# A change to a kernel

A Trainium2 kernel in Tile. Each change is traced through the code before it is run; then its result is given, and at the end why.

## The inputs

From the reference program:

~~~python
D_MODEL = 1024
BATCH = 1
SEQ = 1024
DEPTH = 1
DEC_BATCH = 8
DEC_SEQ = 1
PAST_LEN = 2048
PAGE_SIZE = 128
HEAD_DIM = 64
HEADS_PER_GROUP = 4
DIL_GROUPS = ((128, 1), (512, 4), (2048, 16))
N_ATTN_HEADS = HEADS_PER_GROUP * len(DIL_GROUPS)
QKV_W = N_ATTN_HEADS * HEAD_DIM
ATTN_OUT = HEADS_PER_GROUP * HEAD_DIM
Q_BLOCK = 128
NUM_BUCKETS = 32
MAX_DISTANCE = 2048
D_INNER = 2 * D_MODEL
SSD_HEAD_DIM = 64
SSD_HEADS = D_INNER // SSD_HEAD_DIM
SSD_GROUPS = 8
D_STATE = 128
D_CONV = 4
CONV_DIM = D_INNER + 2 * SSD_GROUPS * D_STATE
SSD_CHUNK = 128
D_FF = 4 * D_MODEL
EPS = 1e-6
N_IN = 3 * QKV_W + D_INNER + CONV_DIM + SSD_HEADS + 2 * D_MODEL
kernel_name = 'hybrid_dilated_attn_ssd_decoder_step'
~~~

The reference program's inputs, by name, type and shape:

~~~text
x_prompt: float32 [1, 1024, 1024]
x_sample: float32 [8, 1, 1024]
cache_kv_g0: float32 [1, 8, 128, 2, 4, 64]
cache_kv_g1: float32 [1, 8, 512, 2, 4, 64]
cache_kv_g2: float32 [1, 8, 2048, 2, 4, 64]
state_ssm: float32 [1, 8, 32, 64, 128]
state_conv: float32 [1, 8, 3, 4096]
c_prompt: float32 [1, 1024]
c_sample: float32 [8, 1024]
rel_bias: float32 [32, 12]
w_ada: float32 [1, 1024, 6144]
b_ada: float32 [1, 6144]
norm1_g: float32 [1, 1024]
norm2_g: float32 [1, 1024]
w_in: float32 [1, 1024, 10528]
conv_w: float32 [1, 4, 4096]
conv_b: float32 [1, 4096]
dt_bias: float32 [1, 32]
a_log: float32 [1, 32]
d_skip: float32 [1, 32]
ssd_norm_g: float32 [1, 2048]
w_o_attn: float32 [1, 256, 1024]
w_o_ssd: float32 [1, 2048, 1024]
w_out: float32 [1, 1024, 1024]
w_up: float32 [1, 1024, 4096]
w_down: float32 [1, 4096, 1024]
final_g: float32 [1024]
~~~

## The kernel

This version passes the check below. Parts that the changes do not touch are left out, as marked.

~~~python
import math
from contextlib import ExitStack
import concourse.bass as bass
import concourse.tile as tile
from concourse import mybir
F32 = mybir.dt.float32
F32R = mybir.dt.float32r
I32 = mybir.dt.int32
AF = mybir.ActivationFunctionType
OP = mybir.AluOpType
AX = mybir.AxisListType
PSUM = bass.MemoryType.PSUM
DRAM = bass.MemoryType.DRAM
D = 1024
S = 1024
NB = 8
NT = S + NB
CH = [(0, 384), (384, 384), (768, 264)]
GROUPS = [(128, 1), (512, 4), (2048, 16)]
EPS = 1e-6
CKB = (19, 10)
Q_C, K_C, V_C, Z_C, X_C, B_C, C_C, DT_C, GA_C, GS_C = (
    0, 768, 1536, 2304, 4352, 6400, 7424, 8448, 8480, 9504)
R_BADA, R_N1, R_N2, R_CB, R_SG = 0, 48, 56, 64, 96
def dap(src, offset, ap):
    return bass.AP(tensor=src.tensor, offset=src.offset + offset, ap=ap)
def trunk(tc, I, O):
    nc = tc.nc
    ctx = ExitStack()
    with ctx:
        _trunk(ctx, tc, nc, I, O)
def _trunk(ctx, tc, nc, I, O):
    V, A, P, T = nc.vector, nc.scalar, nc.gpsimd, nc.tensor
    dma = nc.sync.dma_start
    ctx.enter_context(tc.manual_schedule(engines={mybir.EngineType.PE}))
    consts = ctx.enter_context(tc.tile_pool(name="consts", bufs=1))
    dram = ctx.enter_context(tc.tile_pool(name="dram", bufs=1, space=DRAM))
    psum = ctx.enter_context(tc.tile_pool(name="psum", bufs=1, space=PSUM))
    wp = ctx.enter_context(tc.tile_pool(name="wp", bufs=1))
    hp_ = ctx.enter_context(tc.tile_pool(name="hp", bufs=1))
    def ps_mm():
        return psum.tile([128, 512], F32, name="mm", tag="mm", bufs=3)
    def ps_():
        return psum.tile([128, 512], F32, name="ps", tag="ps", bufs=5)
    def h_tiles(halo=0):
        return tuple([[hp_.tile([128, nt + (halo if ci else 0)], F32R, name=p, tag=f"{p}{ci}", bufs=8)
                       for ci, (_, nt) in enumerate(CH)] for _ in range(8)] for p in ('hh', 'hl'))
    def chs(t):
        return [t[:, t0:t0 + nt] for t0, nt in CH]
    w_in, w_ada, w_oa, w_os, w_out, w_up, w_dn = (
        I[n].rearrange("o a b -> (o a) b") for n in
        ('w_in', 'w_ada', 'w_o_attn', 'w_o_ssd', 'w_out', 'w_up', 'w_down'))
    lastw = [None]
    raws = [(wp, 3)]
    def load_raw(src, r0, kt, c0, n, pool=None, bufs=None):
        if not pool:
            raws.append(raws.pop(0))
            pool, bufs = raws[-1]
        raw = pool.tile([128, 512], F32, name="wraw", tag="wraw", bufs=bufs)
        raw = raw[:, :kt * n].rearrange("p (a b) -> p a b", a=kt)
        cols = src.shape[1]
        lastw[0] = dma(raw, dap(src, r0 * cols + c0, [[cols, 128], [128 * cols, kt], [1, n]]))
        return raw
    def load_w(src, r0, kt, c0, n, into=None, raw=None):
        if raw is None:
            raw = load_raw(src, r0, kt, c0, n)
        if into:
            hi, lo = into
        else:
            hi = wp.tile([128, 512], F32R, name="whi", tag="whi", bufs=4)
            lo = wp.tile([128, 512], F32R, name="wlo", tag="wlo", bufs=4)
        hi, lo = (x[:, :kt * n].rearrange("p (a b) -> p a b", a=kt) for x in (hi, lo))
        A.copy(hi, raw)
        P.tensor_tensor(lo, raw, hi, op=OP.subtract)
        return hi, lo
    class Dense:
        def __init__(self, src, r0, c0, n, x, evac, pre=None, halo=0, nk=None):
            self.a = (src, r0, c0, n, x, evac, pre)
            self.halo = halo
            self.units = self.raw = None
            self.nk = nk or (len(x[0]) if isinstance(x, tuple) else 8)
        def fetch(self, kt=4):
            if self.raw is None:
                src, r0, c0, n, x, *_ = self.a
                nk = self.nk
                self.kt = kt
                self.raw = [load_raw(src, r0 + 128 * k, min(kt, nk - k), c0, n) for k in range(0, nk, kt)]
        def load(self, into=None, kt=4):
            if self.units is None:
                self.fetch(kt)
                src, r0, c0, n, *_ = self.a
                self.units = [None] * self.nk
                for i, raw in enumerate(self.raw):
                    k = i * self.kt
                    u = min(self.kt, self.nk - k)
                    hi, lo = load_w(src, 0, u, c0, n, into=into[i] if into else None, raw=raw)
                    self.units[k:k + u] = [(hi[:, i, :], lo[:, i, :]) for i in range(u)]
        def steps(self):
            src, r0, c0, n, x, evac, pre = self.a
            if pre:
                pre()
            xh, xl = x if isinstance(x, tuple) else x()
            nk = len(xh)
            for ci, (t0, nt) in enumerate(CH):
                idle = 0
                while gated[0] and live[ci // 2] >= CKB[ci // 2] - 1 and idle < 20:
                    clock[0] += 1
                    idle = 0 if pump(2) else idle + 1
                ps = ps_mm()
                m = nt + (self.halo if ci else 0)
                for k in range(nk):
                    wh, wl = self.units[k]
                    a, b = xh[k][ci], xl[k][ci]
                    T.matmul(ps[:n, :m], wh, a, start=(k == 0), stop=False)
                    T.matmul(ps[:n, :m], wh, b, start=False, stop=False)
                    T.matmul(ps[:n, :m], wl, a, start=False, stop=(k == nk - 1))
                evac(ci, t0, nt, ps)
                yield
    sides = []
    live = [0, 0]
    gated = [0]
    clock = [0]
    def rest(n):
        t = clock[0] + n
        while clock[0] < t:
            yield 'wait'
    def pump(n):
        done = 0
        while n > 0:
            for g in list(sides):
                r = next(g, 'end')
                if r == 'end':
                    sides.remove(g)
                if r != 'wait':
                    break
            else:
                return done
            n -= 1
            done += 1
        return done
    def drain():
        while sides:
            clock[0] += 1
            pump(2)
    nxt = []
    def run(jobs, pace=0.0, after=None, ahead=1):
        credit = 0.0
        jobs = list(jobs)
        for i, job in enumerate(jobs):
            job.load()
            if i + 1 < len(jobs):
                jobs[i + 1].load()
            elif after is not None:
                after.load()
            for j in jobs[i + 2:i + 1 + ahead]:
                j.fetch()
            for _ in job.steps():
                clock[0] += 1
                credit += pace
                k = int(credit)
                credit -= k
                pump(k)
    cst = consts.tile([128, 257], F32, name="cst")
    dma(cst, I['c_masks'])
    ident, tri, ones = cst[:, :128], cst[:, 128:256], cst[:, 256:]
    vecT = consts.tile([128, 112], F32, name="vecT")
    cwT = consts.tile([128, 4, 32], F32, name="cwT")
    mod = consts.tile([128, 48, 9], F32, name="mod")
    cT = consts.tile([128, 8, 9], F32, name="cT")
    A1 = consts.tile([128, 8, 9], F32, name="A1")
    dtk = consts.tile([128, 9, 32], F32, name="dtk")
    acs = consts.tile([128, 8, 32], F32, name="acs")
    dcy = consts.tile([128, 8, 32], F32, name="dcy")
    cdk = consts.tile([128, 8, 32], F32, name="cdk")
    dsel = consts.tile([128, 16, 17], F32, name="dsel")
    ysum = consts.tile([128, 8, 9], F32, name="ysum")
    att_d = dram.tile([3, 2, NT, 132], F32, name="att_d")
    xT_d = dram.tile([8, 128, NT], F32, name="xT_d")
    rep1_d = dram.tile([12, 384], F32, name="rep1_d")
    rep_d = dram.tile([12, 128, 384], F32, name="rep_d")
    qkv_d = dram.tile([3, 8, 768], F32, name="qkv_d")
    bc_d = dram.tile([8, 2, 8, 128], F32, name="bc_d")
    ac_d = dram.tile([2, 32, 1024], F32, name="ac_d")
    y_d = dram.tile([16, 128, NT], F32, name="y_d")
    tg_d = dram.tile([16, 128, NT], F32, name="tg_d")
    HALO = 4
    hx_ = h_tiles(HALO)
    hh, hl = hx_
    h_ = tuple([[t[:, HALO if ci else 0:] for ci, t in enumerate(r)] for r in x] for x in hx_)
    def rsqrt_cols(y, v, t):
        V.tensor_scalar(y.bitcast(I32), v.bitcast(I32), -0.5, 1597463007.0, op0=OP.mult, op1=OP.add)
        for _ in range(3):
            V.tensor_tensor(t, v, y, op=OP.mult)
            V.scalar_tensor_tensor(t, t, -0.5, y, op0=OP.mult, op1=OP.mult)
            V.scalar_tensor_tensor(y, t, 1.5, y, op0=OP.add, op1=OP.mult)
    class Mod:
        def __init__(self, q, pool, bufs):
            self.q, self.pool, self.bufs = q, pool, bufs
            self.r = {}
        def raw(self, k):
            if k < 8:
                r = self.r[k] = self.pool.tile([128, 2048], F32, name="wada", tag="wada", bufs=self.bufs)
                lastw[0] = dma(r, dap(w_ada, 128 * k * 6 * D + 2048 * self.q, [[6 * D, 128], [1, 2048]]))
        def steps(self, slow=False):
            for k in range(self.bufs):
                self.raw(k)
            if slow:
                yield from rest(2)
            ps = ps_() if slow else ps_mm()
            V.memset(ps, 0.0)
            if not slow:
                yield
            for k in range(8):
                for j in range(4):
                    T.matmul(ps[32 * j:32 * j + 9, :], cT[:, k, :], self.r[k][:, 512 * j:512 * (j + 1)],
                             start=(k == 0), stop=(k == 7))
                self.raw(k + self.bufs)
                if slow:
                    yield from rest(2)
                else:
                    yield
            m = self.pool.tile([128, 512], F32, name="m4", tag="m4", bufs=1)
            V.tensor_copy(m[:, :256], ps[:, :256])
            A.copy(m[:, 256:], ps[:, 256:])
            if slow:
                yield from rest(1)
            pt = ps_()
            for i in range(4):
                T.transpose(pt[:, i * 128:(i + 1) * 128], m[:, i * 128:(i + 1) * 128], ident)
            f0 = 16 * self.q
            V.tensor_tensor(mod[:, f0:f0 + 16, :].rearrange("p (j i) c -> p j i c", i=4),
                            pt.rearrange("p (i j c) -> p j i c", i=4, j=4)[:, :, :, :9],
                            vecT[:, R_BADA + f0:R_BADA + f0 + 16].rearrange("p (j i) -> p j i", i=4)[:, :, :, None]
                            .to_broadcast([128, 4, 4, 9]), op=OP.add)
            yield
    def col_sums(sq):
        ps = ps_()
        for i in range(3):
            T.matmul(ps[:, i:i + 1], sq[:, i * 128:(i + 1) * 128], ones, start=True, stop=True)
        return ps[:, :3]
    def rstd_cols(sq, scale, eps, pool):
        ps = col_sums(sq)
        r = pool.tile([128, 3, 3], F32, name="rstd", tag="rstd", bufs=2)
        V.tensor_scalar(r[:, 1], ps, scale, eps, op0=OP.mult, op1=OP.add)
        rsqrt_cols(r[:, 0], r[:, 1], r[:, 2])
        return r[:, 0]
    qk_cm = [tc.tile_pool(name="qka", bufs=1), tc.tile_pool(name="qkb", bufs=1, side="right")]
    qk = [qk_cm[0].__enter__(), None]
    dr_cm = tc.tile_pool(name="dr", bufs=1)
    dr = dr_cm.__enter__()
    dtraw = dr.tile([128, NT], F32, name="dtraw")
    p0_cm = tc.tile_pool(name="p0", bufs=1)
    p0 = p0_cm.__enter__()
    px_cm = tc.tile_pool(name="px", bufs=1)
    px = px_cm.__enter__()
    WADA = 4
    def xt_tile():
        return px.tile([128, 1024], F32, name="xt", tag="xt", bufs=5)
    def xT_tile(dt=F32):
        return px.tile([128, 768 if dt == F32 else 1024], dt, name="xT", tag="xT", bufs=4)
# ... lines 261 to 264 left out
    def load_x(ci):
        for j in range(3 * ci, 3 * ci + 3):
            x = xt_tile()
            if j < 8:
                dma(x, I['x_prompt'][0, j * 128:(j + 1) * 128, :])
            else:
                dma(x[:8], I['x_sample'].rearrange("b o d -> (b o) d"))
            xt.append(x)
# ... lines 273 to 281 left out
    ss = p0.tile([128, 9], F32, name="ss")
    V.memset(ss, 1.0)
    rs = p0.tile([128, 2, 9], F32, name="rs")
# ... lines 285 to 300 left out
    def make_x(ci):
        js = range(3 * ci, 3 * ci + 3)
        t0, nt = CH[ci]
        for j in js:
            n = 128 if j < 8 else 8
            junk = xT_tile(mybir.dt.bfloat16)
            A.activation(junk[:n], xt[j][:n], AF.Square, accum_out=ss[:n, j:j + 1])
        c3 = slice(3 * ci, 3 * ci + 3)
# ... lines 309 to 323 left out
        if ci == 2:
            last = (p0.tile([128, 2048], F32, name="wada", tag="wada", bufs=WADA),
                    p0.tile([128, 512], F32, name="m4", tag="m4", bufs=1))
        for k in range(8):
            if ci < 2:
                x = p0.tile([128, nt], F32, name="xn", tag=f"xn{ci}", bufs=8)
# ... lines 330 to 361 left out
    def ck(n=384, count=0, dt=F32):
        k = int(n <= 264)
        live[k] += count
        return ckp.tile([128, (384, 264)[k]], dt, name="ck", tag=f"ck{k}", bufs=CKB[k])
    def abig():
        return at.tile([128, NT], F32, name="big", tag="big", bufs=12)
# ... lines 368 to 385 left out
    def attn_jobs(u, tiles):
# ... lines 387 to 389 left out
        for w, c in enumerate((Q_C, K_C, V_C)):
            def pre():
                while u > 1 and ats[u - 2] in sides:
                    clock[0] += 1
                    pump(2)
                tiles.append(qk[u % 2].tile([128, NT], F32, name="big", tag="big", bufs=3))
# ... lines 396 to 416 left out
    def attn_side(u, tiles):
# ... lines 418 to 423 left out
        bias = at.tile([128, 2, 256], F32, name="bias", tag="bias", bufs=2)
# ... lines 425 to 441 left out
        def tok(j):
            kout = j == 7 if g == 0 else (j % 2 == 1 if g == 1 else True)
            kv = vtok[j] = at.tile([128, 2, 128], F32, name="kv", tag="kv", bufs=5)
# ... lines 445 to 459 left out
        def scores(j):
            nk = 128 * len(kbs[j])
            b0 = 128 if (g < 2 and nk == 128) else 0
            st = sts[j] = at.tile([128, 2, 256], F32, name="st", tag="st", bufs=4)
            o = os_[j] = at.tile([128, 132], F32, name="o", tag="o", bufs=8)
            lm = o[:, 128:132]
            nm = at.tile([128, 2], F32, name="nm", tag="nm", bufs=2)
# ... lines 467 to 478 left out
        def turn(j):
            ps = ps_()
            n = len(kbs[j])
            for kb in range(n):
                for hb in range(2):
                    i = 2 * kb + hb
                    T.transpose(ps[:, i * 128:(i + 1) * 128], sts[j][:, hb, kb * 128:(kb + 1) * 128], ident)
            pt = pts[j] = at.tile([128, 4, 128], F32, name="pt", tag="pt", bufs=2)
            (A.copy if j % 2 else V.tensor_copy)(pt.rearrange("p a b -> p (a b)")[:, :256 * n], ps[:, :256 * n])
# ... lines 488 to 507 left out
        for j in range(11):
# ... lines 509 to 512 left out
            if j == 0:
                row = at.tile([8, 3, 128], F32, name="row", tag="row", bufs=1)
# ... lines 515 to 528 left out
    def decode_attn(g):
# ... lines 530 to 535 left out
        row = dc.tile([8, 3, 256], F32, name="row", tag="row", bufs=1)
        dma(row.rearrange("p k c -> p (k c)"), qkv_d[g])
        bd = dc.tile([8, 4, 129], F32, name="bd", tag="bd", bufs=1)
        dma(bd, dap(rep_d, g * 4 * 128 * 384 + 127, [[384, 8], [128 * 384, 4], [1, 129]]))
        sc = dc.tile([128, 4, 8], F32, name="sc", tag="sc", bufs=1)
        for b in range(8):
            qb = dc.tile([128, 256], F32, name="qb", tag="qb", bufs=2)
            dma(qb, dap(qkv_d, (g * 8 + b) * 768, [[0, 128], [1, 256]]))
            kc = dc.tile([128, 256], F32, name="kc", tag="kc", bufs=4)
# ... lines 545 to 550 left out
        sm = dc.tile([8, 4, 129], F32, name="sm", tag="sm", bufs=1)
        so_ = dc.tile([8, 2, 132], F32, name="so_", tag="so_", bufs=1)
        tm = dc.tile([8, 4, 64], F32, name="tm", tag="tm", bufs=1)
        tv = tm.rearrange("p h d -> p (h d)")
        sn = dc.tile([8, 8], F32, name="sn", tag="sn", bufs=1)
# ... lines 556 to 562 left out
        mx = dc.tile([8, 4], F32, name="mx8", tag="mx8", bufs=1)
# ... lines 564 to 573 left out
        pd = dc.tile([128, 8, 4], F32, name="pd", tag="pd", bufs=1)
# ... lines 575 to 577 left out
        def fetch(b):
            vcs[b] = dc.tile([128, 256], F32, name="vc", tag="kc", bufs=4)
            dma(vcs[b], dap(cache, b * off * 512 + 256, [[dil * 512, 128], [1, 256]]))
# ... lines 581 to 593 left out
        su = [dc.tile([128, 256], F32, name="su", tag="kc", bufs=4) for _ in range(2)]
        for i in range(2):
            (A.copy if i else V.tensor_copy)(su[i], pu[:, 256 * i:256 * i + 256])
        u8 = dc.tile([8, 4, 64], F32, name="u8", tag="u8", bufs=1)
# ... lines 598 to 606 left out
    def dt_side(dp):
        raw = dtraw
        four = dp.tile([128, 32], F32, name="four")
# ... lines 610 to 612 left out
        sel = dp.tile([32, 144], F32, name="sel")
        dma(sel, I['c_sel'])
        bdt = dp.tile([128, 2, 32], F32, name="bdt")
        dma(bdt[:, 0, :], dap(I['dt_bias'], 0, [[0, 128], [1, 32]]))
        dma(bdt[:, 1, :], dap(I['a_log'], 0, [[0, 128], [1, 32]]))
        r17 = dp.tile([32, 17], F32, name="r17")
# ... lines 619 to 624 left out
        x = dp.tile([128, 9, 32], F32, name="x")
# ... lines 626 to 629 left out
        u = dp.tile([128, 9, 32], F32, name="u")
        t = dp.tile([128, 9, 32], F32, name="t")
        t2 = dp.tile([128, 9, 32], F32, name="t2")
        p = dp.tile([128, 9, 32], F32, name="p")
# ... lines 634 to 660 left out
        es = dp.tile([8, 32], F32, name="es")
        A.activation(es, a[:8, 8, :], AF.Exp)
        yield from rest(1)
        for i in range(2):
            ar = dp.tile([32, 2, 512], F32, name="ar", tag="ar", bufs=1)
# ... lines 666 to 675 left out
        r16 = dp.tile([32, 16, 17], F32, name="r16")
# ... lines 677 to 687 left out
    def acc_tiles(dt=F32):
        return [accp.tile([128, NT], dt, name="acc", tag="acc", bufs=8) for _ in range(8)]
    def z_jobs(gi, tl):
        jobs = []
        for t in range(2):
            tl['z'].append([None] * 3)
            def evac(ci, t0, nt, ps, t=t):
                dst = tl['z'][t][ci] = ck(nt, 1)
                th = sa.tile([128, 384], F32, name="th", tag="th", bufs=2)
                A.activation(th[:, :nt], ps[:, :nt], AF.Tanh, scale=0.5)
                V.scalar_tensor_tensor(dst[:, :nt], th[:, :nt], 1.0, ps[:, :nt], op0=OP.add, op1=OP.mult)
                tl['nz'] += 1
            jobs.append(Dense(w_in, 0, Z_C + gi * 256 + t * 128, 128, h_, evac))
        return jobs
    def x_jobs(gi, tl):
        chans = [gi * 256, gi * 256 + 128, 2048 + gi * 128, 3072 + gi * 128]
        st = {}
        def fin():
            pt = ps_()
            for i in range(4):
                T.transpose(pt[:11, i * 128:(i + 1) * 128], st['last'][:, i, :], ident)
            for p, parts in enumerate((((chans[0], 0, 256),), ((chans[2], 0, 128), (chans[3], 128, 128)))):
                t = sa.tile([11, 256], F32, name="tail", tag="tail", bufs=2)
                A.copy(t, pt[:11, p * 256:(p + 1) * 256])
                for lo, o, n in parts:
                    dma(cpr[:, lo:lo + n], t[0:3, o:o + n])
                    dma(dap(O['conv_sample'], 2 * 4096 + lo, [[3 * 4096, 8], [1, n]]), t[3:11, o:o + n])
        tl['fin'] = fin
        jobs = []
        for i, ch in enumerate(chans):
            f = ch // 128
            tl['x'].append([None] * 3)
            def evac(ci, t0, nt, ps, i=i, f=f):
# ... lines 721 to 731 left out
                if nt > n:
                    V.scalar_tensor_tensor(acc[:, n:nt], ps[:, x0 + n:x0 + nt], w[3], cvs[:, f, :],
                                           op0=OP.mult, op1=OP.add)
                    if i == 0:
                        st['last'] = sa.tile([128, 4, 11], F32, name="last", tag="last", bufs=2)
                    A.copy(st['last'][:, i, :], ps[:, x0 + n - 3:x0 + nt])
                th = sa.tile([128, 384], F32, name="th", tag="th", bufs=2)
# ... lines 739 to 745 left out
    D_ = {}
    def ssd_sides(gi, tl):
        X, Z = tl['x'], tl['z']
        hs = slice(4 * gi, 4 * gi + 4)
        def at_(i, c):
            return X[i][c // 3][:, (c % 3) * 128:(c % 3) * 128 + 128]
        sam = slice(256, 264)
        def decode():
# ... lines 754 to 758 left out
            rb = sa.tile([11, 256], F32, name="rb", tag="tail", bufs=2)[:8].rearrange("p (k n) -> p k n", k=2)
# ... lines 760 to 765 left out
            def load(bh):
                if bh > 3:
                    return
                bc = sd.tile([128, 2, 2, 128], F32, name="bc", tag="bc", bufs=3)
                dma(bc, dap(bc_d, gi * 2048 + bh * 256, [[0, 128], [1024, 2], [128, 2], [1, 128]]))
                hs_ = []
                for t in range(2):
                    r0 = bh * 2 * 262144 + (4 * gi + 2 * t) * 8192
                    hst = sd.tile([128, 2, 128], F32, name="hst", tag="hst", bufs=6)
                    dma(hst, dap(ws, r0, [[128, 128], [262144, 2], [1, 128]]))
                    hs_.append((r0, hst))
                got[bh] = bc, hs_
# ... lines 778 to 780 left out
            for bh in range(4):
                load(bh + 2)
                bc, hs_ = got[bh]
                for t, (r0, hst) in enumerate(hs_):
                    ds = dsel[:, 2 * gi + t, :]
                    dx = sd.tile([128, 8], F32, name="dx", tag="dx", bufs=2)
                    xcol = X[t][2][:, 256 + 2 * bh:258 + 2 * bh]
                    V.tensor_tensor(dx[:, :2], xcol, ds[:, 2 * bh:2 * bh + 2], op=OP.mult)
                    for i in range(2):
                        tmp = sd.tile([128, 128], F32, name="tmp", tag="tmp", bufs=3)
# ... lines 791 to 799 left out
        A_, S_ = {}, {}
        def load(n):
            if n < 64:
                ar = D_[n] = sd.tile([128, 4, 128], F32, name="ar", tag="ar", bufs=4)
                dma(ar, dap(ac_d, 4 * (n // 8) * 1024 + n % 8 * 128, [[0, 128], [1024, 4], [1, 128]]))
        def prep(c):
            rows = D_.pop(8 * gi + c)
            ar = sd.tile([128, 4, 128], F32, name="aw", tag="aw", bufs=4)
            er = None
            if c:
                er = sd.tile([128, 2, 128], F32, name="er", tag="er", bufs=4)
# ... lines 811 to 818 left out
            xd = sd.tile([128, 4, 64], F32, name="xd", tag="xd", bufs=4)
            xw = sd.tile([128, 4, 64], F32, name="xw", tag="xw", bufs=4)
            bt = sd.tile([128, 128], F32, name="bt", tag="bt", bufs=4)
            cb = sd.tile([128, 128], F32, name="cb", tag="cb", bufs=2)
# ... lines 823 to 835 left out
        def state(c):
            ar, er, xd, xw, bt = A_[c]
            pst = ps_()
            T.matmul(pst[:, :256], bt, xw.rearrange("p h d -> p (h d)"), start=True, stop=True)
            st = S_[c] = sd.tile([128, 256], F32, name="state", tag="state", bufs=3)
            if c:
                P.tensor_tensor(st.rearrange("p (h d) -> p h d", h=4),
                                S_[c - 1].rearrange("p (h d) -> p h d", h=4),
                                cdk[:, c, hs, None].to_broadcast([128, 4, 64]), op=OP.mult)
                V.tensor_tensor(st, pst[:, :256], st, op=OP.add)
            else:
                A.copy(st, pst[:, :256])
# ... lines 848 to 867 left out
        def gate(ci):
            t0, nt = CH[ci]
            sq = sq_[ci] = [sd.tile([128, 384], F32, name="sq", tag="sq", bufs=2) for _ in range(2)]
            for t in range(2):
                P.tensor_tensor(X[t][ci][:, :nt], X[t][ci][:, :nt], Z[t][ci][:, :nt], op=OP.mult)
                dma(y_d[2 * gi + t, :, t0:t0 + nt], X[t][ci][:, :nt])
                A.activation(sq[t][:, :nt], X[t][ci][:, :nt], AF.Square)
            V.tensor_tensor(sq[0][:, :nt], sq[0][:, :nt], sq[1][:, :nt], op=OP.add)
            if nt < 384:
                V.memset(sq[0][:, nt:], 0.0)
            live[ci // 2] -= 4
        def sums(ci):
            V.tensor_copy(ysum[:, gi, 3 * ci:3 * ci + 3], col_sums(sq_[ci][0]))
        def chunks():
# ... lines 882 to 910 left out
            fin = sd.tile([128, 2, 128], F32, name="fin", tag="er", bufs=4)
# ... lines 912 to 914 left out
        def finish_():
            for ci in range(3):
                while tl['c'] < min(8, 3 * ci + 3) or tl['nz'] < 6 or (ci == 2 and not tl['dec']):
                    yield 'wait'
                yield from rest(1)
                gate(ci)
                yield from rest(2)
                sums(ci)
                yield
        return [finish_(), chunks(), decode()]
    def finish(gens):
        idle = 0
        while any(g in sides for g in gens):
            clock[0] += 1
            idle = 0 if pump(2) else idle + 1
            assert idle < 50
# ... lines 931 to 934 left out
    wdt = wp.tile([128, 512], F32, name="wdt", tag="whi", bufs=4)[:, :256].rearrange("p (k c) -> p k c", k=8)
    aj[0][0].load()
    dma(wdt, dap(w_in, DT_C, [[w_in.shape[1], 128], [128 * w_in.shape[1], 8], [1, 32]]))
    def dt_part(ci):
        t0, nt = CH[ci]
        ps = ps_mm()
        for k in range(8):
            j = k % 4
            T.matmul(ps[32 * j:32 * j + 32, :nt], wdt[:, k, :], xn[k, ci], start=(k < 4), stop=(k > 3))
        V.tensor_copy(dtraw[:, t0:t0 + nt], ps[:, :nt])
    load_x(1)
    wt = [p0.tile([128, 2048], F32R, name="wada", tag="wada", bufs=WADA) for _ in range(2)]
# ... lines 947 to 955 left out
    def first_(i):
        next(gens[i])
        clock[0] += 1
# ... lines 959 to 982 left out
    at_cm = tc.tile_pool(name="at", bufs=1, side="right")
    at = at_cm.__enter__()
    dc_cm = tc.tile_pool(name="dc", bufs=1, side="right")
    dc = dc_cm.__enter__()
    qk[1] = qk_cm[1].__enter__()
    dp_cm = tc.tile_pool(name="dt", bufs=1)
# ... lines 989 to 1001 left out
    ck_cm = tc.tile_pool(name="ck", bufs=1)
    ckp = ck_cm.__enter__()
    sa_cm = tc.tile_pool(name="sa", bufs=1)
    sa = sa_cm.__enter__()
    cvs = sa.tile([128, 32, 8], F32, name="cvs")
    def conv_side():
# ... lines 1008 to 1015 left out
        for f0 in (0, 16):
# ... lines 1017 to 1023 left out
            c, t = (sa.tile([128, 384], F32, name="th", tag="th", bufs=2)[:, :128]
# ... lines 1025 to 1041 left out
    sd_cm = tc.tile_pool(name="sd", bufs=1)
    sd = sd_cm.__enter__()
    def gate_job(i, f, pool, bufs):
        def ev(ci, t0, nt, ps):
            t = pool.tile([128, 384], F32, name="tg", tag="tg", bufs=bufs)
            A.activation(t[:, :nt], ps[:, :nt], AF.Tanh, scale=0.5)
            dma(tg_d[8 * i + f, :, t0:t0 + nt], t[:, :nt])
        return Dense(w_in, 0, (GA_C, GS_C)[i] + f * 128, 128, h_, ev)
# ... lines 1050 to 1068 left out
    gt_cm = tc.tile_pool(name="gt", bufs=1)
    gt = gt_cm.__enter__()
    GTB = 9
    def tg():
        return gt.tile([128, 384], F32, name="tg", tag="tg", bufs=GTB)
    mg_cm = tc.tile_pool(name="mg", bufs=1)
    mg = mg_cm.__enter__()
    yt_cm = tc.tile_pool(name="yt", bufs=1)
    yt = yt_cm.__enter__()
    mm_cm = tc.tile_pool(name="mgm", bufs=1)
    mgm = mm_cm.__enter__()
    A2 = A1
    V.tensor_scalar(A2, mod[:, 32:40, :], 1.0, None, op0=OP.add)
    V.tensor_tensor(A2, A2, vecT[:, R_N2:R_N2 + 8, None].to_broadcast([128, 8, 9]), op=OP.mult)
    V.tensor_scalar(mod[:, 16:24, :], mod[:, 16:24, :], 0.5, None, op0=OP.mult)
    yx = [([], []) for _ in range(4)]
    def yt_tiles():
        return tuple([chs(yt.tile([128, NT], F32R, name="yt", tag="yt", bufs=8)) for _ in range(4)]
                     for _ in range(2))
    def hl_tiles():
        return tuple([[hp_.tile([128, nt], F32R, name="yl", tag=f"hl{ci}", bufs=8)
                       for ci, (_, nt) in enumerate(CH)] for _ in range(4)] for _ in range(2))
    def ac_tiles():
        t = [chs(t) for t in acc_tiles(F32R)]
        return t[:4], t[4:]
    def yprep(q, tiles):
        for x, y in zip(yx[q], tiles()):
            x.extend(y)
        r = mg.tile([128, 3, 18], F32, name="yr", tag="yr", bufs=2)
        V.tensor_scalar(r[:, 1], ysum[:, 2 * q:2 * q + 2, :].rearrange("p g c -> p (g c)"), 1.0 / 256, 4 * EPS,
                        op0=OP.mult, op1=OP.add)
        rsqrt_cols(r[:, 0], r[:, 1], r[:, 2])
        parts = [(g, ci) for ci in range(3) for g in range(2)]
        st = {}
        def load(i):
            if i < 6:
                g, ci = parts[i]
                t0, nt = CH[ci]
                st[i] = []
                for t in range(2):
                    y = tg()
                    dma(y[:, :nt], y_d[4 * q + 2 * g + t, :, t0:t0 + nt])
                    st[i].append(y[:, :nt])
        load(0)
        load(1)
        yield from rest(1)
        for i, (g, ci) in enumerate(parts):
            nt = CH[ci][1]
            ps = ps_()
            for k in range(3):
                c = 9 * g + 3 * ci + k
                T.transpose(ps[:, k * 128:(k + 1) * 128], r[:, 0, c:c + 1].to_broadcast([128, 128]), ident)
            for t in range(2):
                y = st[i][t]
                c = R_SG + 4 * q + 2 * g + t
                V.scalar_tensor_tensor(y, y, vecT[:, c:c + 1], ps[:, :nt], op0=OP.mult, op1=OP.mult)
                hi, lo = (x[2 * g + t][ci] for x in yx[q])
                A.copy(hi, y)
                V.tensor_tensor(lo, y, hi, op=OP.subtract)
            load(i + 2)
            yield from rest(1)
    ath = [mg.tile([128, NT], F32R, name=f"ath{t}") for t in range(2)]
    atlo = [mg.tile([128, NT], F32R, name=f"atl{t}") for t in range(2)]
    at2 = tuple([chs(t) for t in x] for x in (ath, atlo))
    def merge():
        ms = {}
        def load(j):
            n = 128 if j < 8 else 8
            m = ms[j] = mgm.tile([128, 3, 2, 132], F32, name="m", tag="m", bufs=3)
            dma(m[:n].rearrange("p g t c -> p (g t) c"),
                dap(att_d, j * 128 * 132, [[132, n], [NT * 132, 6], [1, 132]]))
        def weigh(j):
            n = 128 if j < 8 else 8
            m = ms[j]
            mx = mgm.tile([128, 2, 2], F32, name="mx", tag="mx", bufs=2)
            e = mgm.tile([128, 3, 2, 2], F32, name="e", tag="e", bufs=2)
            w = mgm.tile([128, 3, 2, 2], F32, name="w", tag="w", bufs=2)
            V.tensor_tensor(mx[:n], m[:n, 0, :, 130:132], m[:n, 1, :, 130:132], op=OP.max)
            V.tensor_tensor(mx[:n], mx[:n], m[:n, 2, :, 130:132], op=OP.max)
            V.tensor_tensor(e[:n], m[:n, :, :, 130:132], mx[:n, None].to_broadcast([n, 3, 2, 2]), op=OP.subtract)
            A.activation(e[:n], e[:n], AF.Exp)
            V.tensor_tensor(w[:n], e[:n], m[:n, :, :, 128:130], op=OP.mult)
            V.tensor_tensor(mx[:n], w[:n, 0], w[:n, 1], op=OP.add)
            V.tensor_tensor(mx[:n], mx[:n], w[:n, 2], op=OP.add)
            V.reciprocal(mx[:n], mx[:n])
            V.tensor_tensor(e[:n], e[:n], mx[:n, None].to_broadcast([n, 3, 2, 2]), op=OP.mult)
            for g in range(3):
                uv = m[:n, g, :, :128].rearrange("p t (h d) -> p t h d", h=2)
                P.tensor_tensor(uv, uv, e[:n, g, :, :, None].to_broadcast([n, 2, 2, 64]), op=OP.mult)
            V.tensor_tensor(m[:n, 0, :, :128], m[:n, 0, :, :128], m[:n, 1, :, :128], op=OP.add)
            V.tensor_tensor(m[:n, 0, :, :128], m[:n, 0, :, :128], m[:n, 2, :, :128], op=OP.add)
        def turn(j):
            n = 128 if j < 8 else 8
            m = ms[j]
            ps = ps_()
            for t in range(2):
                T.transpose(ps[:, t * 128:t * 128 + n], m[:n, 0, t, :128], ident[:n, :n])
            for t in range(2):
                sl = slice(j * 128, j * 128 + n)
                A.copy(ath[t][:, sl], ps[:, t * 128:t * 128 + n])
                V.tensor_tensor(atlo[t][:, sl], ps[:, t * 128:t * 128 + n], ath[t][:, sl], op=OP.subtract)
        for j in range(12):
            if j < 9:
                load(j)
            if 1 <= j < 10:
                weigh(j - 1)
            if j >= 3:
                turn(j - 3)
            yield from rest(1)
    def os_job(q, f):
        def ev(ci, t0, nt, ps):
            if q == 0:
                A.copy(sacc[f][ci], ps[:, :nt])
            elif q == 1:
                V.tensor_tensor(sacc[f][ci], ps[:, :nt], sacc[f][ci], op=OP.add)
            else:
                t = sacc[f][ci]
                V.tensor_tensor(t, ps[:, :nt], t, op=OP.add)
                V.scalar_tensor_tensor(t, ts[f][1][ci], 1.0, t, op0=OP.add, op1=OP.mult)
        def pre():
            ts[f] = {}
            for i in (1, 0):
                ts[f][i] = []
                for t0, nt in CH:
                    g = tg()[:, :nt]
                    dma(g, tg_d[8 * i + f, :, t0:t0 + nt])
                    ts[f][i].append(g)
        if q < 2:
            return Dense(w_os, 512 * q, f * 128, 128, yx[q], ev, nk=4)
        return Dense(w_os, 1024, f * 128, 128, lambda: [yx[2][i] + yx[3][i] for i in range(2)], ev,
                     pre=pre, nk=8)
    def oa_job(f):
        def ev(ci, t0, nt, ps):
            t = ts[f][0][ci]
            V.scalar_tensor_tensor(t, t, 1.0, ps[:, :nt], op0=OP.add, op1=OP.mult)
            P.tensor_tensor(t, t, sacc[f][ci], op=OP.add)
            hi = hp_.tile([128, nt], F32R, name="hh", tag=f"hh{ci}", bufs=8)
            lo = hp_.tile([128, nt], F32R, name="hl", tag=f"hl{ci}", bufs=8)
            g_[0][f].append(hi)
            g_[1][f].append(lo)
            A.copy(hi, t)
            V.tensor_tensor(lo, t, hi, op=OP.subtract)
        return Dense(w_oa, 0, f * 128, 128, at2, ev)
    def add_gated(x, t0, nt, ps, gate):
        n = min(S, t0 + nt) - t0
        V.scalar_tensor_tensor(x[:, t0:t0 + n], ps[:, :n], gate[:, 0:1], x[:, t0:t0 + n],
                               op0=OP.mult, op1=OP.add)
        if nt > n:
            tm = consts.tile([128, 8], F32, name="gtmp", tag="gtmp", bufs=2)
            V.tensor_tensor(tm, ps[:, n:nt], gate[:, 1:9], op=OP.mult)
            V.tensor_tensor(x[:, S:], x[:, S:], tm, op=OP.add)
    def wo_job(f):
        def ev(ci, t0, nt, ps):
            add_gated(x1[f], t0, nt, ps, mod[:, 16 + f, :])
            sl = slice(t0, t0 + nt)
            if f == 0:
                A.activation(ssq[ci][:, :nt], x1[f][:, sl], AF.Square)
            else:
                sq = tg()
                A.activation(sq[:, :nt], x1[f][:, sl], AF.Square)
                V.tensor_tensor(ssq[ci][:, :nt], ssq[ci][:, :nt], sq[:, :nt], op=OP.add)
            wo_n[ci] += 1
        return Dense(w_out, 0, f * 128, 128, lambda: g_, ev)
    ts = {}
    preps = [yprep(q, x) for q, x in enumerate((yt_tiles, hl_tiles, ac_tiles, yt_tiles))]
    mgs = merge()
    sides.extend([preps[0], mgs])
    os_ = [[os_job(q, f) for f in range(8)] for q in range(3)]
    run([gate_job(*g, gt, GTB) for g in gates], after=os_[0][0], pace=3.0)
    finish([preps[0], mgs])
    mm_cm.__exit__(None, None, None)
    accp = ctx.enter_context(tc.tile_pool(name="accp", bufs=1, side="right"))
    sacc = [[hp_.tile([128, nt], F32, name="sacc", tag=f"hh{ci}", bufs=8) for ci, (_, nt) in enumerate(CH)]
            for _ in range(8)]
    sides.extend(preps[1:3])
    run(os_[0], after=os_[1][0], pace=1.0)
    finish([preps[1]])
    sides.append(preps[3])
    run(os_[1], after=os_[2][0], pace=1.0)
    finish(preps[2:])
    g_ = tuple([[] for _ in range(8)] for _ in range(2))
    wo = [wo_job(f) for f in range(8)]
    run([j for f in range(8) for j in (os_[2][f], oa_job(f))], after=wo[0])
    x1 = acc_tiles()
    for f in range(8):
        dma(x1[f], xT_d[f])
    yt_cm.__exit__(None, None, None)
    mg_cm.__exit__(None, None, None)
    wx_cm = tc.tile_pool(name="wx", bufs=1)
    wx = wx_cm.__enter__()
    n2_cm = tc.tile_pool(name="n2", bufs=1, side="right")
    n2 = n2_cm.__enter__()
    ssq = [n2.tile([128, 384], F32, name=f"ssq{i}") for i in range(3)]
    wo_n = [0, 0, 0]
    def norm2(ci):
        t0, nt = CH[ci]
        sl = slice(t0, t0 + nt)
        n = min(S, t0 + nt) - t0
        while wo_n[ci] < 8:
            yield 'wait'
        if nt < 384:
            V.memset(ssq[ci][:, nt:], 0.0)
        yield from rest(2)
        r = rstd_cols(ssq[ci], 1.0 / D, EPS, n2)
        yield from rest(1)
        ps = ps_()
        for i in range(3):
            T.transpose(ps[:, i * 128:(i + 1) * 128], r[:, i:i + 1].to_broadcast([128, 128]), ident)
        for f in range(8):
            t = n2.tile([128, 384], F32, name="ht", tag="ht", bufs=3)
            V.tensor_tensor(t[:, :nt], x1[f][:, sl], ps[:, :nt], op=OP.mult)
            A.activation(t[:, :n], t[:, :n], AF.Identity, bias=mod[:, 24 + f, 0:1], scale=A2[:, f, 0:1])
            if nt > n:
                V.tensor_tensor(t[:, n:nt], t[:, n:nt], A2[:, f, 1:9], op=OP.mult)
                V.tensor_tensor(t[:, n:nt], t[:, n:nt], mod[:, 24 + f, 1:9], op=OP.add)
            (A.copy if f % 2 else V.tensor_copy)(uh[f][ci], t[:, :nt])
            (V if f % 2 else P).tensor_tensor(ul[f][ci], t[:, :nt], uh[f][ci], op=OP.subtract)
        yield
    def run_by_chunk(jobs, pace, after=()):
        gens = [j.steps() for j in jobs]
        after = list(after)
        for ci in range(3):
            for i, g in enumerate(gens):
                next(g)
                if ci and after:
                    after.pop(0).load()
                clock[0] += 1
                pump(pace)
    def up_job(f, x, i):
        def ev(ci, t0, nt, ps):
            dh, dl = x[0][i], x[1][i]
            sl = slice(t0, t0 + nt)
            r = ml.tile([128, 384], F32, name="r", tag="r", bufs=3)
            A.activation(r[:, :nt], ps[:, :nt], AF.Relu)
            V.tensor_tensor(r[:, :nt], r[:, :nt], r[:, :nt], op=OP.mult)
            A.copy(dh[:, sl], r[:, :nt])
            V.tensor_tensor(dl[:, sl], r[:, :nt], dh[:, sl], op=OP.subtract)
        return Dense(w_up, 0, f * 128, 128, lambda: u_, ev)
    run(wo[:4], pace=1)
    u_ = h_tiles()
    uh, ul = u_
    norms = [norm2(i) for i in range(3)]
    sides.extend(norms)
    for f in range(4, 8):
        wo[f].load(into=[tuple(wx.tile([128, 512], F32R, name="wx", tag="wx", bufs=16) for _ in range(2))
                         for _ in range(2)])
    xs = [([], []) for _ in range(8)]
    ups = [[up_job(blk * 4 + i, xs[blk], i) for i in range(4)] for blk in range(8)]
    run_by_chunk(wo[4:], 4, ups[0][:2])
    while norms[0] in sides:
        clock[0] += 1
        if next(norms[0], 'end') == 'end':
            sides.remove(norms[0])
    wx_cm.__exit__(None, None, None)
    gt_cm.__exit__(None, None, None)
    ml_cm = tc.tile_pool(name="ml", bufs=1)
    ml = ml_cm.__enter__()
    raws.append((ml, 3))
    def windows():
        for k in range(2):
            with tc.issue_after(lastw[0].ins):
                dma(dap(O['conv_sample'], k * 4096, [[3 * 4096, 8], [1, 4096]]),
                    dap(I['state_conv'], (k + 1) * 4096, [[3 * 4096, 8], [1, 4096]]))
            yield from rest(1)
        for b in range(8):
            for g in range(3):
                off = GROUPS[g][0]
                for r in range(0, off - 1, 128):
                    n = min(128, off - 1 - r)
                    with tc.issue_after(lastw[0].ins):
                        dma(dap(O[f'kv_g{g}_sample'], (b * off + r) * 512, [[512, n], [1, 512]]),
                            dap(I[f'cache_kv_g{g}'], (b * off + r + 1) * 512, [[512, n], [1, 512]]))
                    yield from rest(1)
    def down_job(blk, f, x):
        def ev(ci, t0, nt, ps):
            add_gated(x1[f], t0, nt, ps, mod[:, 40 + f, :])
        return Dense(w_dn, blk * 512, f * 128, 128, x, ev)
    for blk in range(8):
        x = xs[blk]
        for i, n in enumerate(("dh", "dl")):
            x[i].extend(ml.tile([128, NT], F32R, name=n, tag=n, bufs=6) for _ in range(4))
        downs = [down_job(blk, f, tuple([chs(t) for t in y] for y in x)) for f in range(8)]
        if blk == 0:
            run_by_chunk(ups[0][:2], 4, ups[0][2:3])
            finish(norms)
            n2_cm.__exit__(None, None, None)
            sides.append(windows())
            run(ups[0][2:] + downs, pace=1, ahead=3)
        elif blk < 7:
            run(ups[blk] + downs, pace=1, ahead=3)
    with tc.tile_pool(name="fn", bufs=1) as fn:
        fgb = ml.tile([128, NT], F32R, name="dh", tag="dh", bufs=6).bitcast(F32)[:, :1024]
        jk = ml.tile([128, NT], F32R, name="dl", tag="dl", bufs=6).bitcast(F32)
        dma(fgb, dap(I['final_g'], 0, [[0, 128], [1, 1024]]))
        rows = {}
        dn = [0, 0, 0]
        def out_rows(j):
            n = 128 if j < 8 else 8
            return n, slice(j * 128, j * 128 + n)
        def turn(j, f0, f1, ps=None, c0=0):
            n, sl = out_rows(j)
            if j not in rows:
                rows[j] = fn.tile([128, 1024], F32, name="xo", tag="xo", bufs=3)
            if ps is None:
                ps = ps_()
            for k in range(f0, f1):
                T.transpose(ps[:n, c0 + (k - f0) * 128:c0 + (k - f0 + 1) * 128], x1[k][:, sl], ident)
            def evac(acc):
                w = (f1 - f0) * 128
                A.activation(jk[:n, :w], ps[:n, c0:c0 + w], AF.Square, accum_out=acc[:n])
                V.tensor_tensor(rows[j][:n, f0 * 128:f1 * 128], ps[:n, c0:c0 + w],
                                fgb[:n, f0 * 128:f1 * 128], op=OP.mult)
            return evac
        def put(j, r):
            n, sl = out_rows(j)
            o = O['y_prompt'][0, sl, :] if j < 8 else O['y_sample'].rearrange("b o d -> (b o) d")
            if j == 7:
                A.mul(rows[j][:n], rows[j][:n], r[:n])
            else:
                V.tensor_scalar(rows[j][:n], rows[j][:n], r[:n], None, op0=OP.mult)
            dma(o, rows[j][:n])
        def final(ci):
            s2 = fn.tile([128, 6, 3], F32, name="s2", tag="s2", bufs=2)
            V.memset(s2[:, :3], 1.0)
            js = range(3 * ci, 3 * ci + 3)
            for f0, f1 in ((0, 4), (4, 8)) if ci < 2 else ((0, 4), (4, 6), (6, 8)):
                while dn[ci] < f1:
                    yield 'wait'
                yield from rest(int(f1 < 8))
                p = (f0 + 1) // 3
                if ci < 2:
                    for i, j in enumerate(js):
                        turn(j, f0, f1)(s2[:, p, i:i + 1])
                        yield from rest(1)
                else:
                    ps = [ps_(), ps_()] if f0 else [None]
                    evs = [turn(j, f0, f1, ps[i // 2] if f0 else None, i % 2 * 256 if f0 else 0)
                           for i, j in enumerate(js)]
                    for i, ev in enumerate(evs):
                        ev(s2[:, p, i:i + 1])
            V.tensor_tensor(s2[:, 3], s2[:, 0], s2[:, 1], op=OP.add)
            if ci == 2:
                V.tensor_tensor(s2[:, 3], s2[:, 3], s2[:, 2], op=OP.add)
            V.tensor_scalar(s2[:, 3], s2[:, 3], 1.0 / D, EPS, op0=OP.mult, op1=OP.add)
            rsqrt_cols(s2[:, 4], s2[:, 3], s2[:, 5])
            for i, j in enumerate(js):
                put(j, s2[:, 4, i:i + 1])
            yield
        run(ups[7], after=downs[0])
        downs[1].load()
        hw = h_tiles()
        hw = [[t for f in range(8) for t in x[f][:2]] for x in hw]
        for f in range(2, 8):
            q = (2 * f - 4, 2 * f - 3)
            downs[f].load(into=[(hw[0][i], hw[1][i]) for i in q], kt=2)
        gens = [d.steps() for d in downs]
        for ci in range(3):
            sides.append(final(ci))
            for f in range(8):
                next(gens[f])
                dn[ci] += 1
                clock[0] += 1
                pump(2)
        drain()
    ml_cm.__exit__(None, None, None)
def shape_consts():
    import numpy as np
    masks = np.ones((128, 257), np.float32)
    i = np.arange(128)
    masks[:, :128] = np.eye(128)
    masks[:, 128:256] = i[:, None] <= i[None, :]
    onehot = np.zeros((33, 3, 384), np.float32)
    for g, (_, dil) in enumerate(GROUPS):
        for y in range(384):
            delta = 255 - y
            if 0 <= delta <= 128:
                dist = delta * dil
                if dist < 16:
                    b = dist
                else:
                    r = np.float32(np.log(np.float32(dist) / np.float32(16)))
                    b = 16 + int(np.float32(r / np.float32(math.log(2048 / 16))) * np.float32(16))
                    b = min(b, 31)
                onehot[b, g, y] = 1.0
            else:
                onehot[32, g, y] = 1.0
    sel = np.zeros((32, 144), np.float32)
    for h in range(32):
        sel[h, (h % 2) * 64:(h % 2) * 64 + 64] = 1.0
        sel[h, 128 + h // 2] = 1.0
    return {'c_masks': masks, 'c_onehot': onehot, 'c_sel': sel}
_INS = ['x_prompt', 'x_sample', 'cache_kv_g0', 'cache_kv_g1', 'cache_kv_g2', 'state_ssm', 'state_conv',
        'c_prompt', 'c_sample', 'rel_bias', 'w_ada', 'b_ada', 'norm1_g', 'norm2_g', 'w_in', 'conv_w',
        'conv_b', 'dt_bias', 'a_log', 'd_skip', 'ssd_norm_g', 'w_o_attn', 'w_o_ssd', 'w_out', 'w_up',
        'w_down', 'final_g']
_OUTS = {
    'y_prompt': (1, 1024, 1024), 'y_sample': (8, 1, 1024),
    'kv_g0_prompt': (1, 1, 128, 2, 4, 64), 'kv_g1_prompt': (1, 1, 512, 2, 4, 64),
    'kv_g2_prompt': (1, 1, 1024, 2, 4, 64),
    'ssm_prompt': (1, 1, 32, 64, 128), 'conv_prompt': (1, 1, 3, 4096),
    'kv_g0_sample': (1, 8, 128, 2, 4, 64), 'kv_g1_sample': (1, 8, 512, 2, 4, 64),
    'kv_g2_sample': (1, 8, 2048, 2, 4, 64),
    'ssm_sample': (1, 8, 32, 64, 128), 'conv_sample': (1, 8, 3, 4096),
}
def kernel(**inputs):
# ... lines 1474 to 1479 left out
    I = {n: nc.dram_tensor(n, a.shape, mybir.dt.from_np(a.dtype), kind="ExternalInput").ap()
         for n, a in arrays.items()}
    O = {n: nc.dram_tensor(n, s, F32, kind="ExternalOutput").ap() for n, s in _OUTS.items()}
# ... lines 1483 to 1487 left out
~~~

## The check

Each version is built for the chip and then run in the instruction-level simulator with its race detector on. The run must end, and the outputs must be finite and agree with the reference within bounds. A version can fail by a data race, a semaphore race, a deadlock, NaN or inf, wrong values, a read of memory that it has not written, or a refusal by the build. The simulator fills memory that was never written with NaN and refuses most reads of bytes that still belong to an earlier tile. Tile gives a tile its slot at its first write; tiles of one tag take their slots in the order in which the code first writes them, while other ready work may be reordered; a deadlock over slots is found when the kernel is built.

## Change 1, to the kernel above

~~~diff
--- before.py
+++ after.py
@@ -32,7 +32,7 @@
 def _trunk(ctx, tc, nc, I, O):
     V, A, P, T = nc.vector, nc.scalar, nc.gpsimd, nc.tensor
     dma = nc.sync.dma_start
-    ctx.enter_context(tc.manual_schedule(engines={mybir.EngineType.PE}))
+    ctx.enter_context(tc.manual_schedule(engines={mybir.EngineType.PE, mybir.EngineType.Activation, mybir.EngineType.DVE}))
     consts = ctx.enter_context(tc.tile_pool(name="consts", bufs=1))
     dram = ctx.enter_context(tc.tile_pool(name="dram", bufs=1, space=DRAM))
     psum = ctx.enter_context(tc.tile_pool(name="psum", bufs=1, space=PSUM))
~~~

### Trace

1. The diff has one hunk. `tc.manual_schedule(engines={...PE})` becomes `{...PE, Activation, DVE}`. It touches no buffer, bank, tag, shape or index. It changes how the ACT and DVE streams are ordered: they join PE in keeping the order in which the code issues, where ready work could overtake before. GpSimd and the DMA queue stay with the scheduler.

2. No operand, space or dependency changes, so legality, PSUM pairing and byte totals stay as they are. What can change is progress. An ACT or DVE first write that waits for a slot now holds back everything behind it on that engine. The question for each tag is whether the slot's last reader needs something issued later on the blocked engine.

3. Ordinary `run`: `whi` has bufs=4 and a job of nk=8, kt=4 takes two. Job i and job i+1 hold four. Job i+2 loads only after job i's `steps()` has been issued in full. The `A.copy(hi, raw)` of job i+2 therefore waits only on PE work whose inputs were issued earlier. Closed by `jobs[i + 1].load()` standing before `for _ in job.steps()`.

4. `tg` has GTB=9. Two `yprep` generators keep two parts of two tiles each, eight in all, and `load(i + 2)` follows the reads of part i. `os_job.pre` takes six, and the next f comes after `os_job(2, f)` and `oa_job(f)` have read them. These are in code order.

5. `dh`/`dl` have bufs=6. Each block holds four, and the previous block's downs are issued before the next block's ups. `fgb` takes one `dh` slot by DMA, leaving five for block 7's four. `jk` is first written in `final`, with four `dl` live. Nothing waits on the future here.

6. `run_by_chunk` is different: it runs chunk by chunk across jobs and loads in the middle. For `run_by_chunk(wo[4:], 4, ups[0][:2])`, the weights of wo[4:] lie in `wx`, and wo[:4] are fully issued. ups[0][0] and ups[0][1] take all four `whi` and all four `wlo` slots.

7. For `run_by_chunk(ups[0][:2], 4, ups[0][2:3])`, at ci=1, i=0, after `next(g)`, the line `if ci and after: after.pop(0).load()` runs. It issues `A.copy(hi, raw)` for ups[0][2], a fifth `whi` tile. Its slot is that of ups[0][0], whose last reads are the matmuls of chunk 2, issued four steps after chunk 1 began at the latest. Could PE reach those without ACT?

8. PSUM alone would allow it: `mm` has three slots, and after job 0's chunk 1 is evacuated, job 1 chunk 1 and job 0 chunk 2 need only two. So the outcome turns on the moving operand `u_` of chunk 2, that is `uh[k][2]`, `ul[k][2]`, written in `norm2(2)`.

9. Count the clock from the start of the wo[4:] call. With four jobs per chunk, `wo_n[2]` becomes 8 in step 12. The pump after clock 12 lets `norm2(2)` do its memset and enter `rest(2)`, target 14. ups chunk 0 takes steps 13 and 14; the pump at 14 issues `rstd_cols` and enters `rest(1)`, target 15. Step 15 is ups[0][0] chunk 1: `next(g)`, then the load of ups[0][2], and only then `clock[0] += 1` and `pump(pace)`, which issues the body of `norm2(2)`.

10. Hence on ACT the order is: Relu and copy of job 0 chunk 1, `A.copy(hi...)` for ups[0][2], then `A.activation(t[:, :n], ... AF.Identity ...)` and the odd-f `A.copy(uh[f][ci], ...)` of chunk 2. The first copy waits for the slot read by ups[0][0]'s chunk 2 matmuls. Those read `uh[k][2]`, made by the Identity activations behind that copy. The cycle is closed: ACT copy, PE chunk 2, ACT norm.

11. Could the count be moved by the gate in `steps`? It acts only with `gated[0]` set and `live` near CKB; the lines that set `gated` are left out. `gate` takes `live` down by four per chunk, and the SSD work is over here, so a full pool is not expected. Before the change ACT could take the norm work first, which broke the wait.

12. The bodies of chunks, decode, scores, values and others are partly left out, so further such waits there are not judged. A wait there would be of the same class.

13. Forecast: a slot cycle between the early `whi` copy and the chunk 2 normalisation, certain under in-order ACT and found when the kernel is built.

Verdict before the run: it deadlocks (chance of passing: 6 in 100).

### Result

The version deadlocked.

~~~text
DeadlockException: Deadlock detected!
Tile wraw_19429 (needed by I-19430, InstDMACopy from kernel.py::62) is waiting for a slot of tag 'wraw' (without tag= or offset=, a tile's tag is its name) of pool 'wp' (bufs=3); all of that tag's slots are held by wraw_19153, wraw_19316, wraw_19328.
Tile wraw_19528 (needed by I-19529, InstDMACopy from kernel.py::62) is waiting for a slot of tag 'wraw' (without tag= or offset=, a tile's tag is its name) of pool 'ml' (bufs=3); all of that tag's slots are held by wraw_19155, wraw_19318, wraw_19330.
Tile whi_19157 (needed by I-19159, InstTensorCopy from kernel.py::73) is waiting for a slot of tag 'whi' (without tag= or offset=, a tile's tag is its name) of pool 'wp' (bufs=4); all of that tag's slots are held by whi_18678, whi_18682, whi_18719, whi_18723.
If the tiles on a line above must be live at the same time, raise bufs= for their tag or give some of them another tag.
  line 1483, in kernel: with tile.TileContext(nc) as tc:
~~~

## Trying a fix

Step 7, with the order in step 10, found this fault. `whi_19157`, needed by `I-19159`, is the early load of `ups[0][2]`. The four held `whi` tiles, 18678 to 18723, are those of `ups[0][0]` and `ups[0][1]`. The two `wraw` lines are later fetches stuck behind it.

~~~diff
--- before.py
+++ after.py
@@ -1291,5 +1291,5 @@
             for i, g in enumerate(gens):
                 next(g)
-                if ci and after:
+                if ci == 2 and after:
                     after.pop(0).load()
                 clock[0] += 1
~~~

At `ci == 2` the load follows `next(g)`, so chunk 2 of `ups[0][0]`, the last reader of the wanted slots, and `norm2(2)` are already issued. The ACT copy then waits only backwards. The first call still loads both jobs, at i=0 and i=1. No size or clock count changes. The printed `dh`, `hh`, `s2` and `xo` waits afterwards also point backwards; the risk is a later wait that the deadlock hid. Chance of passing: 88 in 100.

The patched version passed the check.

The run confirms that the order is now free of slot cycles and that the outputs still agree; the patched version was not run on a chip. The patch cures the fault and keeps PE, ACT and DVE in code order. It gives up some early loading: `ups[0][2]` is fetched and copied two steps later. In the `wo[4:]` call, where the fault did not require it, both loads move four steps later.

## Why change 1 failed

The rule: on an engine kept in code order, a first write may wait only for slots whose last readers depend on nothing that the same engine issues later. It comes from two facts together: Tile gives a tile its slot at its first write, and on each engine that `manual_schedule` names, nothing issued behind that write on the same engine may pass it. Before the change ACT was scheduled freely, so the Identity activations of `norm2(2)` could be taken ahead of the waiting copy.

On a chip. The build stops while the instructions are being ordered, so no program exists and nothing reaches a chip.

The trace in hindsight. Steps 9 and 10 decided it: the count 12, 14, 15 recomputes exactly, and the load precedes that pump. Step 7's "at the latest" is a loose bound, since chunk 2 of `ups[0][0]` comes two steps after its chunk 1. Step 11 rested on left-out lines that set `gated`; the result fits its expectation. Step 12's unseen bodies held no such wait: the patched version keeps the same three engines in code order and passed. The message does not name the PE or norm instructions, but the patch, which only moves the loads inside `run_by_chunk`, removed the deadlock, which supports that link.

To carry over. When an engine is moved to code-order issue, check every first write to a tile that it makes, those of weight loads issued mid-loop included: find what frees its slot, and whether that needs work the same engine issues later, counting the side generators' clock exactly where they issue that work.
